# A change to a kernel

A Trainium2 kernel in raw Bass. Each change is traced through the code before it is run; then its result is given, and at the end why.

## The inputs

From the reference program:

~~~python
D_MODEL = 1024
BATCH = 1
SEQ = 512
DEPTH = 1
D_MIX = D_MODEL
ATT_WIDTH = D_MIX // 2
POOL_WIDTH = D_MIX - ATT_WIDTH
HEAD_DIM = 64
N_HEADS = ATT_WIDTH // HEAD_DIM
IDX_HEADS = 4
IDX_DIM = 64
IDX_ROPE_DIM = 32
INDEX_TOPK = 256
POOL_WINDOWS = (2, 4, 8, 16)
N_POOL_GROUPS = len(POOL_WINDOWS)
POOL_CH = POOL_WIDTH // N_POOL_GROUPS
D_FF = 2816
ROPE_THETA = 10000.0
NORM_EPS = 1e-6
Q_BLOCK = 128
IN_SPLITS = (ATT_WIDTH, ATT_WIDTH, ATT_WIDTH, IDX_HEADS * IDX_DIM, IDX_DIM, IDX_HEADS, POOL_WIDTH)
IN_COLS = sum(IN_SPLITS)
GRID_W = 64
CTX_LEN = 256
A_HEADS = 8
A_KV_HEADS = 2
A_GROUPS = A_HEADS // A_KV_HEADS
B_HEADS = 8
B_KV_HEADS = 2
B_GROUPS = B_HEADS // B_KV_HEADS
WINDOW = 128
BLOCK = 128
CONV_WIDTH = 3
LN_EPS = 1e-5
QK_EPS = 1e-6
N_MOD = 6
DEEPNORM_ALPHA = (2.0 * DEPTH) ** 0.25
DEEPNORM_BETA = (8.0 * DEPTH) ** -0.25
OFF_QA = 0
OFF_KA = OFF_QA + A_HEADS * HEAD_DIM
OFF_VA = OFF_KA + A_KV_HEADS * HEAD_DIM
OFF_QB = OFF_VA + A_KV_HEADS * HEAD_DIM
def setup_inputs(seed=0):
    out = dict(first_inputs(seed))
    for name, value in second_inputs(seed + 1).items():
        if name != "x":
            out[name + "_2"] = value
    return out
def setup_inputs(seed=0):
    import zlib
    import numpy as np
    out = dict(_drawn_inputs(seed))
    spreads = {}
    factors = {'ffn1_norm': 4.541,
     'mix_norm': 3.858,
     'q_norm': 8.0,
     'k_norm': 8.0,
     'ffn2_norm': 7.579,
     'ctx_2': 8.0,
     'c_ctx_2': 4.854,
     'b_mod_2': 6.121,
     'b_in_2': 8.0,
     'attn_sink_2': 8.0,
     'q_norm_g_2': 8.0,
     'k_norm_g_2': 8.0,
     'w_branch_a_2': 2.715,
     'w_branch_b_2': 3.194,
     'ln1_b_2': 2.873,
     'conv_b_2': 8.0,
     'ln2_b_2': 2.851}
    for name, (base, spread) in spreads.items():
        noise = np.random.default_rng([zlib.crc32(name.encode()), seed]).standard_normal(out[name].shape)
        drawn = base * np.exp(spread * noise) if base else spread * noise
        out[name] = jnp.asarray(drawn.astype(out[name].dtype))
    for name, factor in factors.items():
        out[name] = (out[name] * factor).astype(out[name].dtype)
    return out
~~~

## The kernel

This version passes the check below. Parts that the changes do not touch are left out, as marked.

~~~python
from contextlib import ExitStack
import numpy as np
import concourse.bass as bass
from concourse import mybir
F32 = mybir.dt.float32
F32R = mybir.dt.float32r
I32 = mybir.dt.int32
ALU = mybir.AluOpType
ACT = mybir.ActivationFunctionType
AX_X = mybir.AxisListType.X
P = 128
D = 1024
S = 512
KT = D // P
ST = S // P
# ... lines 16 to 39 left out
SLOTS = 4
SLAB = 8 * P
# ... lines 42 to 62 left out
    before = np.where(col >= row, np.float32(0), neg)
    after = np.where(col <= row, np.float32(0), neg)
# ... lines 65 to 70 left out
        for where, half in parts:
# ... lines 72 to 84 left out
        self.engine, self.sem, self.n, self.links = engine, sem, 0, 0
# ... lines 86 to 111 left out
def _build(nc, t, stack):
    stages = []
    def stage(name, slabs, width, sources):
# ... lines 115 to 117 left out
        stages.append(dict(name=name, slabs=slabs, width=width, sources=sources, base=base,
# ... lines 119 to 130 left out
    def rows(name, w, first, width, per):
        stage(name, KT // per, per * width, lambda i, j: [
            (0, kview(w)[:, j * per:(j + 1) * per, first:first + width])])
# ... lines 134 to 171 left out
        room, first = where
# ... lines 173 to 181 left out
    actH = at("actH", ("act", 0), KT * S, F32R)
# ... lines 183 to 190 left out
    wL = at("wL", ("low", 0), SLOTS * SLAB, F32R)
# ... lines 192 to 231 left out
        g, first, _ = VEC[name]
# ... lines 233 to 235 left out
    ur = at("ur", ("free", 2 * S), S)
    h = at("h", ("free", 3 * S), S)
    xnat = at("xnat", ("hid", 0), ST * D)
    vec_rows = at("vec_rows", ("hid", ST * D), 4 * P)
    mod_raw = at("mod_raw", ("free", 4 * S), 4096)
    mod_acc = at("mod_acc", ("free", 4 * S + 4096), 1024)
    hcH = [at("hcH0", ("kv", 4 * S), 4 * CTX, F32R), at("hcH1", ("free", 12 * S + 9 * P), 4 * CTX, F32R)]
    hcL = [at("hcL0", ("hid", 6 * S), 4 * CTX, F32R), at("hcL1", ("hid", 14 * S), 4 * CTX, F32R)]
    ctx_nat = at("ctx_nat", ("kv", 0), CT * D)
    tA = at("tA", ("free", 0), S)
    tB = at("tB", ("free", S), S)
    u_pool = at("u_pool", ("free", 2 * S), 4 * S)
    work = at("work", ("free", 6 * S), 9 * P)
    v1 = at("v1", ("free", 6 * S + 9 * P), ST * ATT)
    pool_w = at("pool_w", ("free", 10 * S + 9 * P), 4 * P)
    kctx = at("kctx", ("kv", 0), 4 * P)
    rel = at("rel", ("free", 12 * S + 9 * P), 2 * S)
    qiT = at("qiT", ("hid", 0), 4 * S)
    kiT = at("kiT", ("hid", 4 * S), S)
    rel_room = [at(f"rel_i{n}", ("hid", n * S), S) for n in (5, 6, 7, 11, 12, 13, 14, 15)]
    pi = at("pi", ("hid", KT * S), ST * IDX_COLS)
    q1 = at("q1", ("hid", 0), ST * ATT)
    k1 = at("k1", ("hid", KT * S), ST * ATT)
    qT1 = at("qT1", ("kv", 4 * P), NH * P)
    kT1 = at("kT1", ("act", 0), 4 * S)
    attn1 = at("attn1", ("free", 2 * S), ST * ATT)
    prob1 = [at(f"prob1_{n}", ("act", 8 * S + n * 768), 768) for n in range(3)]
    probT1 = at("probT1", ("act", 8 * S + 3 * 768), 2 * 768)
    prob2A = [at(f"prob2A{n}", (("high", "low")[n // 4], 2 * SLAB + n % 4 * S), S) for n in range(8)]
    prob2B = [at(f"prob2B{n}", ("free", 8 * S + n * S), S) for n in range(4)]
    prob2B += [at(f"prob2B{n + 4}", ("free", 8320 - NKV * (CTX + S) + n * S), S) for n in range(3)]
    prob2B += [at("prob2B7", ("kv", 0), S)]
    total2A = [at(f"total2A{n}", ("free", (ST + n) * S), S) for n in range(4)]
    total2B = [at(f"total2B{n}", ("kv", (n + 1) * S), S) for n in range(2)]
    total2B += [at(f"total2B{n + 2}", ("const", CONST["causal"][0] + n * S), S) for n in range(2)]
    shifted_q = [at(f"shifted_q{n}", ("stats", n * S), S, F32R) for n in range(3)]
    shifted_q += [at("shifted_q3", ("free", ST * 1536), S, F32R)]
    qB0 = at("qB0", ("raw", 3 * SLAB), NH * P, F32R)
    qA1 = at("qA1", ("raw", 2 * SLAB), NH * P, F32R)
    qB1 = at("qB1", ("raw", 0), NH * P, F32R)
    identR = at("identR", ("const", CONST["causal"][0]), P, F32R)
    maskR = at("maskR", ("const", CONST["sin2"][0]), 2 * P, F32R)
    neg_max = sb("neg_max", 20, F32R)
    unit = sb("unit", DH)
    nat = at("nat", ("free", 0), ST * 1536)
    bias2 = at("bias2", ("free", ST * 1536), 1536)
    tC = at("tC", ("free", ST * 1536 + 1536), 640)
    gates = at("gates", ("hid", 0), 16 * S)
    qA = at("qA", ("act", 0), NH * S, F32R)
    qB = at("qB", ("act", NH * S), NH * S, F32R)
    qA0 = at("qA0", ("const", CONST["cos1"][0]), NH * P, F32R)
    attnT = at("attnT", ("free", 0), 8 * S)
    attnL = at("attnL", ("free", 0), 8 * S, F32R)
    mA = at("mA", ("free", 2 * ST * ATT), S)
    mB = at("mB", ("free", 2 * ST * ATT + S), S)
    cg = at("cg", ("free", 0), 2 * S)
    cu = at("cu", ("free", 2 * S), 2 * S)
    h3 = at("h3", ("free", 6 * S), S)
    sq2 = at("sq2", ("free", 4 * S), 2 * S)
    dev = at("dev", ("free", 10 * S), 2 * S)
    early = at("early", ("free", 7 * S), S)
    ln2_gB = at("ln2_gB", ("kv", 0), D)
    ln2_bB = at("ln2_bB", ("kv", D), D)
    out_nat = at("out_nat", ("free", 8 * S), ST * D)
    aff = at("aff", ("free", 8 * S), 2 * HS)
# ... lines 301 to 307 stand in the diff
    late_gate = sem("late_gate")
    table_ready = sem("table_ready")
    v_late, v_block = sem("v_late"), sem("v_block")
    raw_in = [sem(f"raw_in{j}") for j in range(SLOTS)]
    mod_in = [sem(f"mod_in{q}") for q in range(2)]
    cleared = sem("cleared")
    hi_ready = sem("hi_ready")
    lo_ready = sem("lo_ready")
    slab_done = sem("slab_done")
    drained_v, drained_a = sem("drained_v"), sem("drained_a")
    v_step, a_step, p_step = sem("v_step"), sem("a_step"), sem("p_step")
    vec_T, cols_ready = sem("vec_T"), sem("cols_ready")
    gain_in, gain_T, gain_ready = sem("gain_in"), sem("gain_T"), sem("gain_ready")
    xT = sem("xT")
    act_hi = sem("act_hi")
    act_ready = sem("act_ready")
    hid_ready = sem("hid_ready")
    sq_ready = sem("sq_ready")
    acc_done = sem("acc_done")
    row_sum, rn_ready, row_bcast = sem("row_sum"), sem("rn_ready"), sem("row_bcast")
    stat_out = sem("stat_out")
    silu_ready = sem("silu_ready")
    h_ready, h_high = sem("h_ready"), sem("h_high")
    silu_c_ready = sem("silu_c_ready")
    mod_half, mod_sum, mod_cols = sem("mod_half"), sem("mod_sum"), sem("mod_cols")
    ctx_T, ctx_drained, hc_ready = sem("ctx_T"), sem("ctx_drained"), sem("hc_ready")
    kctx_ready = sem("kctx_ready")
    idx_rot, idx_T, idx_cols, idx_keys, idx_qk, idx_rel, idx_rel_used = (sem(n) for n in (
        "idx_rot", "idx_T", "idx_cols", "idx_keys", "idx_qk", "idx_rel", "idx_rel_used"))
    qi_zero = sem("qi_zero")
    scored = sem("scored")
    pooled, pool_mm, pool_hi, pool_lo = sem("pooled"), sem("pool_mm"), sem("pool_hi"), sem("pool_lo")
    k_scaled, k_rot = sem("k_scaled"), sem("k_rot")
    q_scaled, q_rot = sem("q_scaled"), sem("q_rot")
    exp_begun = sem("exp_begun")
    qk_sq, qk_rot, qk_T, qk_out = sem("qk_sq"), sem("qk_rot"), sem("qk_T"), sem("qk_out")
    att_qk, q2_rot, q2_T, q2_hi, q2_lo, k2_hi = (sem(n) for n in ("att_qk", "q2_rot", "q2_T", "q2_hi", "q2_lo", "k2_hi"))
    logit, probs, prob_T, probT_a, probT_v, pv, attn_out = (sem(n) for n in (
        "logit", "probs", "prob_T", "probT_a", "probT_v", "pv", "attn_out"))
    lg_done, lg_max, shift_ready, shift_T, shift_row = (sem(n) for n in (
        "lg_done", "lg_max", "shift_ready", "shift_T", "shift_row"))
    q_copied, sink_diag, tables2 = sem("q_copied"), sem("sink_diag"), sem("tables2")
    turned_qk, prob_ready, step_pv, added_p, added_v = (sem(n) for n in (
        "turned_qk", "prob_ready", "step_pv", "added_p", "added_v"))
    total_done, inverted, values_out = sem("total_done"), sem("inverted"), sem("values_out")
    attn_high, attn_low = sem("attn_high"), sem("attn_low")
    sink_sum, sink_exp = sem("sink_sum"), sem("sink_exp")
    low_zero = sem("low_zero")
    at_T, at_hi, at_lo = sem("at_T"), sem("at_hi"), sem("at_lo")
    gate_ready = sem("gate_ready")
    mean_sum, centred, scaled, shifted = sem("mean_sum"), sem("centred"), sem("scaled"), sem("shifted")
    normed_x, sq_added, act_low = sem("normed_x"), sem("sq_added"), sem("act_low")
    conv_c, conv_act = sem("conv_c"), sem("conv_act")
    fin_T, fin_sum, fin_mean, fin_sq, fin_copy = (sem(n) for n in (
        "fin_T", "fin_sum", "fin_mean", "fin_sq", "fin_copy"))
    ln_var, ln_root, x_second, less_mean = sem("ln_var"), sem("ln_root"), sem("x_second"), sem("less_mean")
    fin_early, early_copy, early_sq = sem("fin_early"), sem("early_copy"), sem("early_sq")
    fin_var, fin_root, fin_gained = sem("fin_var"), sem("fin_root"), sem("fin_gained")
    fin_offset, fin_centred, fin_gained_p = sem("fin_offset"), sem("fin_centred"), sem("fin_gained_p")
    half_done, half_drained = sem("half_done"), sem("half_drained")
    fin_v, gb_in, stored = sem("fin_v"), sem("gb_in"), sem("stored")
    def units1():
        for tile in range(ST):
            for head in range(NH):
                w = P * (tile + 1)
                half = (slice(0, DH), slice(DH, P))[head % 2]
                yield dict(W=w, bank=head % 4,
                           product=(qT1[half, (tile % 2 * 4 + head // 2) * P:][:, 0:P],
# ... lines 376 to 482 left out
        ring, first = (prob2B, STEP_OF[ST, 0]) if wide(T) else (prob2A, 0)
# ... lines 484 to 494 left out
    def result(buf, T):
        tiles = buf[:, T // ST * 4 * S:][:, 0:4 * S].rearrange("p (k s) -> p k s", s=S)
        return tiles[:, :, T % ST * P:(T % ST + 1) * P]
    def added_to(T, s, kv):
        adds = [(t, e, v) for t, e in STEPS2 for v in range(NKV) if added_by_pool(t, e)]
        return adds.index((T, s, kv)) + 1
    def added_by_pool(T, s):
        return 0 < s < last_step(T) if wide(T) else True
    def attended(buf, what, n):
        return tile(buf, n) if what == "tile" else result(buf, n)
    def tile(buf, n, w=S):
        return buf[:, bass.ds(n * w, w)]
    def bank(b, w=512, first=0):
        return ps[:, b, first:first + w]
    def turned(n, branch):
        what, h, q = TURNS2[n]
        own, other = (lower, upper) if branch == 0 else (upper, lower)
        src = ps[own, TURN_BANK[n], :].rearrange("p (m s) -> p m s", m=2 if what == "c" else 4)
        if what == "q":
            into = queries(branch * ST + q, h)
            return src, into[own], into[other], None
        high, low = ((b[:].rearrange("p (v s) -> p v s", v=NKV)) for b in ((kHA, kHB)[branch], (kLA, kLB)[branch]))
        if what == "c":
            return src, high[own, :, 0:CTX], low[own, :, 0:CTX], high[other, :, 0:CTX]
        src = ps[own, TURN_BANK[n], :]
        return src, high[own, h, CTX:], low[own, h, CTX:], high[other, h, CTX:]
    def part(buf, e):
        return buf[:, (e % 2) * S + SQUARED[e][1]:][:, 0:SQUARED[e][2]]
    def half_of(buf, k, half):
        return buf[:, k * S + half * HS:][:, 0:HS]
    def out_block(n):
        return out_nat[:, (n % ST) * D + (n // ST) * 512:][:, 0:512]
    block = stack.enter_context(nc.Block())
    def rotate(E, link, v, tmp, heads, groups, half, cos, sin, last=None):
        w = groups * 2 * half
        x5 = v if groups == 1 else v.rearrange("p h (g r) -> p h g r", g=groups)
        t5 = tmp if groups == 1 else tmp.rearrange("p h (g r) -> p h g r", g=groups)
        s5 = sin if groups == 1 else sin.rearrange("p (g r) -> p g r", g=groups)
        for to, frm in ((0, half), (half, 0)):
            if groups == 1:
                link(E.tensor_tensor(t5[:, :, to:to + half], x5[:, :, frm:frm + half],
                                     s5[:, to:to + half].unsqueeze(1).broadcast_to([P, heads, half]), ALU.mult))
            else:
                link(E.tensor_tensor(t5[:, :, :, to:to + half], x5[:, :, :, frm:frm + half],
                                     s5[:, :, to:to + half].unsqueeze(1).broadcast_to([P, heads, groups, half]),
                                     ALU.mult))
        link(E.tensor_tensor(v, v, cos.unsqueeze(1).broadcast_to([P, heads, w]), ALU.mult))
        ins = E.tensor_tensor(v, v, tmp, ALU.add)
        if last is None:
            link(ins)
        else:
            ins.then_inc(last, 1)
    def gained(n, part, q):
        return ropeT[:, (2 * n + part) * ST * DH + q * DH:][:, 0:DH]
    q_scale = small[:, 128:160]
    def heads(src, q):
        return src[:, q * ATT:(q + 1) * ATT].rearrange("p (h d) -> p h d", h=NH)
    def rotated(E, link, src, n, q, tmp):
        rotate(E, link, heads(src, q), tmp[:].rearrange("p (h d) -> p h d", h=NH), NH, 1, DH // 2,
               gained(n, 0, q), gained(n, 1, q))
    def times_scale(E, src, scales, q):
        return E.tensor_tensor(heads(src, q), heads(src, q),
                               scales[:, q * NH:][:, 0:NH].unsqueeze(2).broadcast_to([P, NH, DH]), ALU.mult)
    @block.sync
    def _(sp):
# ... lines 560 to 570 stand in the diff
            if st["name"] == "merge" and isinstance(i, int) and i == 0 and j >= 2:
                sp.wait_ge(total_done, ST)
                if j == 3:
                    sp.wait_ge(turned_qk, 2 * STEP_OF[ST, last_step(ST)] + 2)
            if st["name"] == "merge" and i == 1 and j == 0:
                sp.wait_ge(turned_qk, 2 * STEP_OF[ST + 1, last_step(ST + 1)] + 2)
            for c, src, *rows in st["sources"](i, j):
                k, n = src.shape[1], src.shape[2]
                dst = raw[rows[0] if rows else slice(0, P), j * SLAB + c * P:j * SLAB + c * P + k * n].rearrange(
                    "p (k n) -> p k n", k=k)
                sp.dma_start(dst, src).then_inc(raw_in[j], 16)
        def slabs(st, first, end):
            def body(i):
                for j in range(SLOTS):
                    slab(st, i, j)
            if st["name"] == "merge":
                for i in range(first, end):
                    body(i)
            else:
                loop(sp, first, end, body)
        for st in stages:
            begun = 0
            if st["name"] == "f1_up0":
                for j in range(1, SLOTS):
                    slab(st, 0, j, first=True)
                begun = 1
                sp.wait_ge(cleared, 1)
                for name, src in vec_sources[1:]:
                    g, first, n = VEC[name]
                    sp.dma_start(vec_rows[first:first + n, g * P:(g + 1) * P],
                                 src.rearrange("(r c) -> r c", c=P)).then_inc(vec_in, 16)
            if st["name"] == "q":
                sp.wait_ge(mod_cols, 7)
                sp.wait_ge(slab_done, stage_of["idx"]["base"])
                sp.dma_start(pool_w[:].rearrange("c (g d) -> c g d", g=4),
                             t["pool_w"][0].rearrange("g c d -> c g d")).then_inc(misc_in, 16)
            if st["name"] == "f2_up2":
                sp.wait_ge(mod_cols, 12)
                sp.dma_start(bias2[:], t["b_in_2"][0:1, 0:1536].broadcast_to([P, 1536])).then_inc(bias_in, 16)
            if st["name"] == "f3_up1":
                sp.wait_ge(slab_done, stage_of["f3_up0"]["base"])
                sp.dma_start(ln2_gB[:], t["ln2_g_2"].broadcast_to([P, D])).then_inc(gb_in, 16)
                sp.dma_start(ln2_bB[:], t["ln2_b_2"].broadcast_to([P, D])).then_inc(gb_in, 16)
            slabs(st, begun, st["its"])
        for n in range(2 * ST):
            q, half = n // 2, n % 2
            sp.wait_ge(fin_v, n + 1)
            sp.dma_start(t["out"][0, q * P:(q + 1) * P, half * 512:(half + 1) * 512],
                         out_nat[:, q * D + half * 512:q * D + half * 512 + 512]).then_inc(stored, 16)
        sp.wait_ge(stored, 16 * 2 * ST)
    @block.gpsimd
    def _(pool):
        nc.gpsimd.memset(vec_rows[:], 0.0).then_inc(cleared, 1)
        nc.gpsimd.memset(ones[:], 1.0 / D).then_inc(cleared, 1)
        nc.gpsimd.memset(zero[:], 0.0).then_inc(cleared, 1)
        nc.gpsimd.memset(unit[:], 1.0).then_inc(cleared, 1)
        nc.gpsimd.memset(neg_max[:].bitcast(F32), 0.0).then_inc(cleared, 1)
        for g, w in enumerate(POOL_WINDOWS):
            nc.gpsimd.memset(inv_w[:, g:g + 1], 1.0 / w).then_inc(cleared, 1)
        def lows(st, i, then=None, slots=range(SLOTS), halves=(0, 1)):
            for j in slots:
                a, w = j * SLAB, st["width"]
                for n, b in [(n, a + n * (w // 2)) for n in halves]:
                    pool.wait_ge(hi_ready, i * 8 + ((st["base"] + j) * 2 + n + 1))
                    nc.gpsimd.tensor_tensor(wL[:, b:b + w // 2], raw[:, b:b + w // 2], wH[:, b:b + w // 2].bitcast(F32),
                                            ALU.subtract).then_inc(lo_ready, 1)
# ... lines 637 to 667 left out
        def zero_halves(buf, w, done):
            heads = buf[:].rearrange("p (a b s) -> p a b s", b=2, s=w)
            G.memset(heads[upper, :, 0, :], 0.0).then_inc(done, 1)
            G.memset(heads[lower, :, 1, :], 0.0).then_inc(done, 1)
            pool.wait_ge(done, 2)
        def normal_low(n):
# ... lines 674 to 676 left out
            G.tensor_tensor(half_of(actL, k, half), aff[:, (n % 2) * HS:][:, 0:HS], half_of(actH, k, half).bitcast(F32),
# ... lines 678 to 698 left out
        def attended_low(what, n):
            pool.wait_ge(attn_high, highs_to(what, n))
            G.tensor_tensor(attended(attnL, what, n), attended(attnT, what, n), attended(actH, what, n).bitcast(F32),
                            ALU.subtract).then_inc(attn_low, 1)
        for st in stages:
# ... lines 704 to 722 left out
            else:
                if st["name"] == "merge":
                    pool.wait_ge(q2_rot, 1)
                    pool.wait_ge(lo_ready, (st["base"]) * 2)
# ... lines 727 to 730 left out
                if st["name"] == "idx":
                    pool.wait_ge(slab_done, stage_of["ctxkv"]["base"])
                    pool.wait_ge(lo_ready, st["base"] * 2)
# ... lines 734 to 778 left out
    def _(pe):
        def product(out, a, b, first, last):
            return nc.tensor.matmul(out, a, b, start=first, stop=last)
        def split_product(out, wh, wl, xh, xl, first, last):
            product(out, wh, xh, first, False)
            product(out, wh, xl, False, False)
            return product(out, wl, xh, False, last)
        def row_sums(n):
            pe.wait_ge(acc_done, ACC_TOTAL[n])
            for q in range(ST):
                mm = product(ps[:, 4, q:q + 1], acc[:, q * P:(q + 1) * P], ones[:, 0:1], True, True)
            mm.then_inc(row_sum, 1)
        def spread_rows(n, b=5):
            pe.wait_ge(rn_ready, n + 1)
            for q in range(ST):
                mm = product(bank(b, P, q * P), rn[:, q:q + 1].broadcast_to([P, P]), ident, True, True)
            mm.then_inc(row_bcast, 1)
        def feature_tiles(name, opH, opL, ready, K=KT, drained=drained_v, after=None, late=None, peel=0, during=None, tail=None,
                          first=None, paired=False):
            st = stage_of[name]
            def body(i, js=range(SLOTS)):
                for j in js:
                    pe.wait_ge(drained, i * 4 + (drain_base[name] + j - 3))
                    for k in range(K):
                        if k in (0, K // 2):
                            pe.wait_ge(lo_ready, i * 8 + ((st["base"] + j) * 2 + (1 if k == 0 else 2)))
# ... lines 805 to 807 left out
                        mm = split_product(bank(j), wH[:, a:a + P], wL[:, a:a + P],
# ... lines 809 to 815 left out
                        after(i, j)
                    if tail and isinstance(i, int):
                        tail(j, K - 1)
                    if late and j == 1 and not (isinstance(i, int) and i == 0):
                        late(i - 1)
            for i in range(peel):
                if i == 0 and first:
                    first()
                elif i == 0 and paired:
                    slab_pair(name, ready, K, after=after)
                    body(0, range(2, SLOTS))
                else:
                    body(i)
            loop(pe, peel, st["its"] - (1 if tail else 0), body)
            if tail:
                body(st["its"] - 1)
        def slab_pair(name, ready, K, after=None):
            st, d0 = stage_of[name], drain_base[name]
            for ks in (range(K - 1), (K - 1,)):
                for j in range(2):
                    for k in ks:
                        if k == 0:
                            pe.wait_ge(lo_ready, (st["base"] + j + 1) * 2)
                            pe.wait_ge(drained_v, d0 + j - 3)
                        if j == 0:
                            pe.wait_ge(ready[0], ready[1] + k + 1)
                        a = j * SLAB + k * P
                        mm = split_product(bank(j), wH[:, a:a + P], wL[:, a:a + P],
                                           hidH[:, k * S:(k + 1) * S], hidL[:, k * S:(k + 1) * S], k == 0, k == K - 1)
                        if k == K - 1:
                            mm.then_inc(slab_done, 1)
                            if after:
                                after(0, j)
        def token_tiles(name, width, bank0, before, after=None, tiles=None, inside=None, bank_free=None):
            st = stage_of[name]
            before()
            for j in range(SLOTS):
                for kk in range(2):
                    k, a = 2 * j + kk, j * SLAB + kk * width
                    pe.wait_ge(lo_ready, (st["base"] + j) * 2 + kk + 1)
                    if tiles is not None:
                        pe.wait_ge(act_ready, tiles + k + 1)
                    for q in range(ST):
                        if bank_free and k == 0:
                            pe.wait_ge(bank_free[0], bank_free[1] + q + 1)
                        xh, xl = (b[:, k * S + q * P:k * S + (q + 1) * P] for b in (actH, actL))
                        o = bank(bank0 + q, width)
                        product(o, xh, wH[:, a:a + width], k == 0, False)
                        product(o, xl, wH[:, a:a + width], False, False)
                        mm = product(o, xh, wL[:, a:a + width], False, k == KT - 1)
                        if name == "v" and k == KT - 1 and q < ST - 1:
                            mm.then_inc(v_block, 1)
                    if inside and kk == 0:
                        inside(j)
                mm.then_inc(slab_done, 1)
                if after:
                    after(j)
        def vector_turns():
            pe.wait_ge(vec_in, VEC_DMAS * 16)
            pe.wait_ge(gain_ready, 1)
            for g in range(4):
                mm = nc.tensor.transpose(bank(7, P, g * P), vec_rows[:, g * P:(g + 1) * P], ident)
            mm.then_inc(vec_T, 1)
        def x_block(k, q):
            return nc.tensor.transpose(bank(X_BANK[k], P, q * P), xnat[:, q * D + k * P:q * D + (k + 1) * P], ident)
# ... lines 881 to 893 stand in the diff
            pe.wait_ge(gain_ready, 1)
            for k in range(4, KT):
                if k == KT - 1:
                    pe.wait_ge(act_ready, 1)
                    pe.wait_ge(drained_v, 1)
                for q in range(ST):
                    mm = x_block(k, q)
                mm.then_inc(xT, 1)
        def first_slabs():
# ... lines 903 to 916 stand in the diff
                mm = split_product(bank(0), wH[:, k * P:(k + 1) * P], wL[:, k * P:(k + 1) * P],
                                   tile(actH, k), tile(actL, k), False, k == KT - 1)
            mm.then_inc(slab_done, 1)
            for j in range(1, SLOTS):
                pe.wait_ge(drained_v, 4 + [X_BANK[m] for m in X_LAST].index(j) + 1)
                for k in range(KT):
                    if k in (0, KT // 2):
                        pe.wait_ge(lo_ready, j * 2 + (1 if k == 0 else 2))
                    a = j * SLAB + k * P
                    mm = split_product(bank(j), wH[:, a:a + P], wL[:, a:a + P],
                                       tile(actH, k), tile(actL, k), k == 0, k == KT - 1)
                    if (j, k) == (1, 3):
                        vector_turns()
                mm.then_inc(slab_done, 1)
                if j == 2:
                    spread_rows(0)
        def natural(n, ks=range(4)):
            half, q = n // ST, n % ST
            for k in ks:
                mm = nc.tensor.transpose(bank(4 + q, P, k * P), x[:, (4 * half + k) * S + q * P:][:, 0:P], ident)
            if 3 in ks:
                mm.then_inc(fin_T, 1)
            if ks == (0, 1):
                mm.then_inc(fin_early, 1)
        def token_halves(name, ready, K, seen, early, hook):
            st, d0 = stage_of[name], drain_base[name]
            slab_pair(name, ready, K)
            for j in range(2, SLOTS):
                pe.wait_ge(lo_ready, (st["base"] + j + 1) * 2)
                pe.wait_ge(drained_v, d0 + j - 3)
                for k in range(K):
                    a = j * SLAB + k * P
                    mm = split_product(bank(j), wH[:, a:a + P], wL[:, a:a + P],
                                       hidH[:, k * S:(k + 1) * S], hidL[:, k * S:(k + 1) * S], k == 0, k == K - 1)
                    early(j, k)
                mm.then_inc(slab_done, 1)
            for half in range(2):
                for j in range(SLOTS):
                    if half == 0:
                        pe.wait_ge(lo_ready, (st["base"] + 4 + j + 1) * 2)
                        pe.wait_ge(drained_v, d0 + j + 1)
                    else:
                        pe.wait_ge(half_drained, seen + j + 1)
                    for k in range(K):
                        a = j * SLAB + k * P
                        mm = split_product(bank(j, HS, half * HS), wH[:, a:a + P], wL[:, a:a + P],
                                           half_of(hidH, k, half), half_of(hidL, k, half), k == 0, k == K - 1)
                        if k == K - 1:
                            mm.then_inc(slab_done if half else half_done, 1)
                        hook(half, j, k)
        def last_down(ready, K):
            d0 = drain_base["f3_down2"]
            def hook(half, j, k):
                if half == 0 and j in (1, 2) and k == K - 1:
                    pe.wait_ge(drained_v, d0 + 4)
                    for q in (2 * j - 2, 2 * j - 1):
                        natural(q)
                if (half, j, k) == (1, 0, 1):
                    pe.wait_ge(fin_sum, ST)
                    pe.wait_ge(half_drained, 2 * 4)
                    for q in range(2):
                        natural(ST + q)
                if (half, j, k) == (1, 2, K - 1):
                    pe.wait_ge(drained_v, d0 + 6)
                    for q in range(2, ST):
# ... lines 982 to 989 left out
        def third_slabs():
            st, d0 = stage_of["f3_up0"], drain_base["f3_up0"]
            for half in range(2):
                for js in ((0, 1, 2), (3,)):
                    for k in range(KT):
                        for j in js:
                            if half == 0 and k == 0:
                                pe.wait_ge(drained_v, d0 + j - 3)
                            if half == 0 and k in (0, KT // 2):
                                pe.wait_ge(lo_ready, (st["base"] + j) * 2 + (1 if k == 0 else 2))
# ... lines 1000 to 1003 left out
                            mm = split_product(bank(j, HS, half * HS), wH[:, a:a + P], wL[:, a:a + P],
                                               half_of(actH, k, half), half_of(actL, k, half), k == 0, k == KT - 1)
# ... lines 1006 to 1016 left out
        def up_down(name, hid0, first_hook, during=None):
            for n, (f0, nf) in enumerate(PARTS_OF[name]):
# ... lines 1019 to 1023 left out
                feature_tiles(f"{name}_up{n}", actH, actL, ready, after=hooked,
# ... lines 1025 to 1050 left out
        def context_turn():
# ... lines 1052 to 1055 left out
            for k in range(KT):
                for q in range(CT):
                    mm = nc.tensor.transpose(bank(4 + k // 2, P, (k % 2) * CTX + q * P),
                                             ctx_nat[:, q * D + k * P:q * D + (k + 1) * P], ident)
# ... lines 1060 to 1070 left out
        for j in range(SLOTS):
            pe.wait_ge(lo_ready, (st["base"] + j + 1) * 2)
            for kk in range(4):
# ... lines 1074 to 1078 left out
                for q in range(CT):
# ... lines 1080 to 1083 left out
                    product(bank(b, 256), xh, wH[:, a:a + 256], k == 0, False)
                    product(bank(b, 256), xl, wH[:, a:a + 256], False, False)
                    mm = product(bank(b, 256), xh, wL[:, a:a + 256], False, k == KT - 1)
# ... lines 1087 to 1092 left out
        def idx_turns():
            pe.wait_ge(idx_rot, ST)
            for q in range(ST):
                a = q * IDX_COLS
                for pair in range(2):
                    nc.tensor.transpose(bank(4 + pair, P, q * P), pi[:, a + pair * P:a + (pair + 1) * P], ident)
                mm = nc.tensor.transpose(ps[0:IDX_DIM, 6, q * P:(q + 1) * P], pi[:, a + 2 * P:a + 2 * P + IDX_DIM], ident)
            mm.then_inc(idx_T, 1)
        def idx_score(n):
# ... lines 1102 to 1109 left out
            product(bank(4 + n % 4, P * (q + 1)), qiT[:, head * S + q * P:][:, 0:P], kiT[:, 0:P * (q + 1)],
                    True, True).then_inc(idx_qk, 1)
        st = stage_of["pool"]
        for j in range(SLOTS):
            pe.wait_ge(lo_ready, (st["base"] + j + 1) * 2)
            pe.wait_ge(drained_v, drain_base["ctxkv"] + j + 1)
            for k in range(KT):
                a = j * SLAB + k * P
                mm = split_product(bank(j), wH[:, a:a + P], wL[:, a:a + P], actH[:, k * S:(k + 1) * S],
# ... lines 1119 to 1133 left out
        def pool_product(g):
# ... lines 1135 to 1142 left out
            product(bank(POOL_BANK[g]), pool_w[:, g * P:(g + 1) * P], u_pool[:, g * S:(g + 1) * S],
                    True, True).then_inc(pool_mm, 1)
        def tile_turn(q):
# ... lines 1146 to 1149 left out
            for src, b in zip((q1, k1), TURN1_BANK[q]):
# ... lines 1151 to 1156 left out
                for pair in range(4):
                    mm = nc.tensor.transpose(bank(b, P, pair * P), src[:, q * ATT + pair * P:][:, 0:P], ident)
# ... lines 1159 to 1183 left out
        def logit_pair(n):
# ... lines 1185 to 1188 left out
            for u in group1[n:n + 2]:
                q, keys = u["product"]
                product(bank(u["bank"], u["W"]), q, keys, True, True).then_inc(att_qk, 1)
# ... lines 1192 to 1203 left out
        def first_attention():
            def values(n):
# ... lines 1206 to 1214 left out
                for b, v in enumerate(u["v"]):
                    mm = product(bank(6 + g % 2, DH, head * DH), probT1[:, (n % 2) * 768 + b * P:][:, 0:P], v,
# ... lines 1217 to 1226 left out
        def logits2(n):
# ... lines 1228 to 1243 left out
            for key, w in pieces:
                out = flat[:, at_col:at_col + w]
                mm = product(out, own, (kHB if wide(T) else kHA)[:, key:key + w], True, True)
# ... lines 1247 to 1259 left out
        def turned_logits(T, e, kv):
# ... lines 1261 to 1274 left out
            product(out, kH[:, a:a + P], queries(T, kv), True, False)
            mm = product(bank(4 + kv), kL[rows, a:a + P], shifted_q[T % 2 * 2 + kv][rows, :], False, m is None)
            if m is not None:
                mm = product(out, maskR[:, m * P:(m + 1) * P], identR[:].unsqueeze(1).broadcast_to([P, 4, P]), False, True)
            mm.then_inc(turned_qk, 1)
        def step_values(T, e):
# ... lines 1281 to 1286 left out
            for kv, half in enumerate((lower, upper)):
                mm = product(ps[half, 7, :], v[:, b * NKV * DH + kv * DH:][:, 0:DH], prob2(T, e, kv)[:],
                             e == 0, e == last_step(T))
            mm.then_inc(step_pv, 1)
        def totals_spread(T):
# ... lines 1292 to 1299 left out
            for kv, half in enumerate((lower, upper)):
                mm = product(ps[half, 6, :], unit[:], total2(T, kv)[:], True, True)
# ... lines 1302 to 1333 left out
        def out1_part(j, ks):
            for k in ks:
# ... lines 1336 to 1338 left out
                mm = split_product(bank(j), wH[:, a:a + P], wL[:, a:a + P],
                                   hidH[:, k * S:(k + 1) * S], hidL[:, k * S:(k + 1) * S], k == 4, k == 3)
            return mm
        def first_out1():
            base = stage_of["out1"]["base"]
            pe.wait_ge(logit, len(group1))
            pe.wait_ge(lo_ready, (base + 1) * 2)
# ... lines 1346 to 1349 left out
            pe.wait_ge(lo_ready, (base + 4) * 2)
# ... lines 1351 to 1395 left out
        def merge_part(j, ks):
            pe.wait_ge(lo_ready, (merge_base + j + 1) * 2)
            for k in ks:
# ... lines 1399 to 1401 left out
                mm = split_product(bank(j + 4 * (k // 4)), wH[:, a:a + P], wL[:, a:a + P],
                                   actH[:, k * S:(k + 1) * S], attnL[:, k * S:(k + 1) * S], k % 4 == 0, k % 4 == 3)
            return mm
        pe.wait_ge(drained_v, drain_base["proj2"])
        feature_tiles("gates", actH, actL, (act_ready, 3 * KT), drained=drained_a, tail=first_turns)
# ... lines 1407 to 1409 left out
        for before in LAST_VALUES[last_step(TILES2 - 1) + 1]:
# ... lines 1411 to 1415 left out
        for j in range(SLOTS):
            pe.wait_ge(lo_ready, (merge_base + 4 + j + 1) * 2)
            pe.wait_ge(drained_v, drain_base["merge"] + j + 1)
            for k in range(KT):
                a = j * SLAB + k * P
                mm = split_product(bank(j + 4 * (k // 4)), wH[:, a:a + P], wL[:, a:a + P],
                                   actH[:, k * S:(k + 1) * S], attnL[:, k * S:(k + 1) * S], k % 4 == 0, k % 4 == 3)
            mm.then_inc(slab_done, 1)
        def provisional_mean(j, k):
# ... lines 1425 to 1428 left out
            product(bank(4), ones[:], acc[:], True, True)
            for q in range(ST):
                mm = product(ps[:, 5, 8 + q:9 + q], acc[:, q * P:(q + 1) * P], ones[:, 0:1], True, True)
            mm.then_inc(mean_sum, 1)
        def moments(half):
            pe.wait_ge(*((drained_v, drain_base["out2"] + KT) if half else (half_drained, 4)))
            pe.wait_ge(sq_added, 4 * (half + 2))
            for q in (2 * half, 2 * half + 1):
                product(ps[:, 5, q:q + 1], acc[:, q * P:(q + 1) * P], ones[:, 0:1], True, True)
                mm = product(ps[:, 5, 4 + q:5 + q], sq[:, q * P:(q + 1) * P], ones[:, 0:1], True, True)
            mm.then_inc(row_sum, 1)
        def spread_moments(half):
            pe.wait_ge(rn_ready, 4 + half)
            for q in (2 * half, 2 * half + 1):
                product(bank(6, P, q * P), rn[:, q:q + 1].broadcast_to([P, P]), ident, True, True)
                mm = product(bank(7, P, q * P), ln_mean[:, q:q + 1].broadcast_to([P, P]), ident, True, True)
# ... lines 1445 to 1450 left out
    def _(act):
# ... lines 1452 to 1463 left out
        def split(st, i, j):
            if st is None:
                return
            a, w = j * SLAB, st["width"]
            act.wait_ge(raw_in[j], i * (16 * st["dmas"]) + 16 * (st["raw"] + st["dmas"]))
# ... lines 1469 to 1498 left out
        for k in range(KT):
            act.wait_ge(xT, k + 1)
            nc.scalar.activation(tile(actH, k), bank(X_BANK[k]), ACT.Copy, scale=gain0[:, k:k + 1]).then_inc(act_hi, 1)
            if k == 0:
                half_of_first_slab(0, first_in)
            if k == 3:
                half_of_first_slab(1, raw_in[0])
        for j in range(1, SLOTS):
            split(stage_of["f1_up0"], 0, j)
        for n in range(2 * ST):
# ... lines 1509 to 1511 left out
            nc.scalar.activation((sq, rB)[n % 2][:], xnat[:, q * D + half * 512:][:, 0:512], ACT.Square,
# ... lines 1513 to 1540 left out
        def normed(name, gain, acc0):
            def drain(i, j):
                m = i * 4 + j
                act.wait_ge(drained_v, i * 4 + (drain_base[name] + j + 1))
                nc.scalar.activation(tile(actH, m), tile(x, m), ACT.Copy, scale=col(gain, m)).then_inc(act_hi, 1)
# ... lines 1546 to 1562 left out
        def token_stage(name, bank0, into, width, wait=None, first=None, order=range(ST)):
# ... lines 1564 to 1573 left out
            for q in order:
                if name == "v":
                    act.wait_ge(v_block, q + 1)
                nc.scalar.activation(into[:, q * width:(q + 1) * width], bank(bank0 + q, width), ACT.Copy,
# ... lines 1578 to 1660 left out
        def modulated(i, j):
            m = i * 4 + j
            act.wait_ge(drained_v, i * 4 + (drain_base["f2_down2"] + j + 1))
            nc.scalar.activation(tile(actH, m), tile(x, m), ACT.Identity, scale=modc[:, bass.ds(m + 8, 1)],
# ... lines 1665 to 1680 left out
        def last_gates(i):
# ... lines 1682 to 1685 left out
            act.wait_ge(lo_ready, merge["base"] * 2)
# ... lines 1687 to 1699 left out
            act.wait_ge(lo_ready, (merge["base"] + 1) * 2)
# ... lines 1701 to 1733 left out
        def attended_high(what, n):
            act.wait_ge(attn_out, GROUPS1 + (ST if what == "tile" else n + 1))
            nc.scalar.activation(attended(actH, what, n), attended(attnT, what, n), ACT.Copy).then_inc(attn_high, 1)
# ... lines 1737 to 1787 left out
        def affine(n):
# ... lines 1789 to 1792 left out
            for into, done in ((aff[:, (n % 2) * HS:][:, 0:HS], shifted), (half_of(actH, k, half), act_hi)):
                nc.scalar.activation(into, half_of(x, k, half), ACT.Identity, scale=ln_col[:, k:k + 1],
                                     bias=ln_col[:, KT + k:KT + k + 1]).then_inc(done, 1)
# ... lines 1796 to 1849 left out
        def squared(n, first=0):
# ... lines 1851 to 1854 left out
            nc.scalar.activation(tile(sq2, p % 2)[:, first:], src, ACT.Square, scale=D ** -0.5,
                                 bias=ssq[:, 8 + q:9 + q], accum_out=ssq[:, 32 + n:33 + n]).then_inc(fin_sq, 1)
        def squared_early(q):
            nc.scalar.activation(early[:, q % 2 * 256:][:, 0:256], bank(4 + q, 256), ACT.Square, scale=D ** -0.5,
# ... lines 1859 to 1862 left out
        def deviation(pair):
            act.wait_ge(fin_var, pair + 1)
            nc.scalar.activation(small[:, 16 + 2 * pair:18 + 2 * pair], small[:, 2 * pair:2 * pair + 2],
# ... lines 1866 to 1893 left out
    def _(dve):
# ... lines 1895 to 1929 left out
        def x_low(k):
            dve.wait_ge(act_hi, k + 1)
            V.scalar_tensor_tensor(tile(actL, k), bank(X_BANK[k]), gain0[:, k:k + 1], tile(actH, k).bitcast(F32),
# ... lines 1933 to 1950 left out
        link(V.tensor_scalar(small[:, 0:ST], small[:, 0:ST], 1.0 / D, RMS_EPS, ALU.mult, ALU.add))
# ... lines 1952 to 2016 left out
        def last_down(name, scale, gain, act0, hi0, sq0, acc0):
            st, d0 = stage_of[name], drain_base[name]
            link(V.memset(acc[:], 0.0))
            def body(i):
                for j in range(SLOTS):
# ... lines 2022 to 2026 left out
                    V.scalar_tensor_tensor(tile(actL, m), tile(x, m), col(gain, m), tile(actH, m).bitcast(F32),
# ... lines 2028 to 2143 left out
        def pick(q, first=0, end=TOPK // 8):
# ... lines 2145 to 2177 left out
        def rest_of_v(n):
            if n == 1:
                pick(3, 5, 6)
                for q, (done, count) in ((1, (v_block, 2)), (3, (slab_done, stage_of["v"]["base"] + SLOTS))):
                    dve.wait_ge(done, count)
# ... lines 2183 to 2314 left out
        def modulated(i):
            for j in range(SLOTS):
# ... lines 2317 to 2323 left out
                V.tensor_tensor(tile(actL, m), h[:], tile(actH, m).bitcast(F32), ALU.subtract).then_inc(act_ready, 1)
# ... lines 2325 to 2551 left out
        def turned_sum(q, first, into, done):
            V.tensor_tensor_reduce(out=out_block(ST + q)[:, first:first + 256], in0=bank(4 + q, 256, first),
                                   in1=zero[:, 0:1].broadcast_to([P, 256]), scale=1.0, scalar=0.0, op0=ALU.add, op1=ALU.add,
                                   accum_out=into[:, q:q + 1]).then_inc(done, 1)
        def early_sums():
# ... lines 2557 to 2562 left out
            link(V.scalar_tensor_tensor(c_half[:, two], rest[:, two], 1.0 / D, c_half[:, two], ALU.mult, ALU.add))
# ... lines 2564 to 2566 left out
        def final_mean(pair):
            two = slice(2 * pair, 2 * pair + 2)
            link(V.scalar_tensor_tensor(md[:, two], rest[:, two], 1.0 / D, c_half[:, two], ALU.mult, ALU.add))
            V.tensor_tensor(mean_off[:, two], c_neg[:, two], md[:, two], ALU.subtract).then_inc(fin_offset, 1)
            link(V.tensor_tensor(m2[:, two], md[:, two], md[:, two], ALU.mult))
            dve.wait_ge(fin_sq, 4 * pair + 2)
            link(V.scalar_tensor_tensor(m2[:, two], squares[0][:, two], LN_EPS, m2[:, two], ALU.add, ALU.subtract))
        def final_var(pair):
            two = slice(2 * pair, 2 * pair + 2)
            dve.wait_ge(fin_sq, 4 * pair + 4)
            V.tensor_tensor(var[:, two], m2[:, two], squares[1][:, two], ALU.add).then_inc(fin_var, 1)
            dve.wait_ge(fin_var, pair + 1)
# ... lines 2579 to 2585 left out
        def final_root(pair):
            two = slice(2 * pair, 2 * pair + 2)
            y, v, a = rn[:, two], var[:, two], small[:, 64:66]
            dve.wait_ge(fin_root, pair + 1)
            link(V.reciprocal(y, small[:, 16 + 2 * pair:18 + 2 * pair]))
# ... lines 2591 to 2604 left out
        link(V.tensor_scalar(c_neg, total, -2.0 / D, None, ALU.mult))
        link(V.tensor_scalar(c_half, total, -1.0 / D, None, ALU.mult))
        V.tensor_scalar(c_bias, total, -2.0 * D ** -1.5, None, ALU.mult).then_inc(fin_mean, 1)
# ... lines 2608 to 2638 left out
        for half in range(2):
# ... lines 2640 to 2645 left out
def kernel(**inputs):
# ... lines 2647 to 2656 left out
    t["out"] = nc.dram_tensor("out_0", (1, S, D), F32, kind="ExternalOutput").ap()
# ... lines 2658 to 2660 left out
~~~

## The check

Each version is built for the chip and then run in the instruction-level simulator with its race detector on. The run must end, and the outputs must be finite and agree with the reference within bounds. A version can fail by a data race, a semaphore race, a deadlock, NaN or inf, wrong values, a read of memory that it has not written, or a refusal by the build. The simulator fills memory that was never written with NaN and refuses most reads of bytes that still belong to an earlier tile.

## Change 1, to the kernel above

~~~diff
--- before.py
+++ after.py
@@ -301,7 +301,7 @@
     ps = stack.enter_context(nc.psum_tensor("ps", [P, 8, 512], F32))
     def sem(name):
         return stack.enter_context(nc.semaphore(name))
-    x_in = [sem(f"x_in{n}") for n in range(2 * ST)]
+    x_in = [sem(f"x_in{n}") for n in range(3 * ST)]
     first_in = sem("first_in")
     vec_in, const_in, misc_in, ctx_in, bias_in = sem("vec_in"), sem("const_in"), sem("misc_in"), sem("ctx_in"), sem("bias_in")
     tables_in = sem("tables_in")
@@ -560,11 +560,17 @@
         def first_half_slab(half, done):
             src = stages[0]["sources"](0, 0)[0][1][:, 4 * half:4 * half + 4, :]
             sp.dma_start(raw[:, half * 512:half * 512 + 512].rearrange("p (k n) -> p k n", k=4), src).then_inc(done, 16)
-        for half in range(2):
-            for q in range(ST):
-                sp.dma_start(xnat[:, q * D + half * 512:][:, 0:512],
-                             t["x"][0, q * P:(q + 1) * P, half * 512:(half + 1) * 512]).then_inc(x_in[half * ST + q], 16)
-            first_half_slab(half, (first_in, raw_in[0])[half])
+        def x_part(q, first, width, done):
+            sp.dma_start(xnat[:, q * D + first:][:, 0:width],
+                         t["x"][0, q * P:(q + 1) * P, first:first + width]).then_inc(done, 16)
+        for q in range(ST):
+            x_part(q, 0, 256, x_in[q])
+        first_half_slab(0, first_in)
+        for q in range(ST):
+            x_part(q, 256, 256, x_in[2 * ST + q])
+        for q in range(ST):
+            x_part(q, 512, 512, x_in[ST + q])
+        first_half_slab(1, raw_in[0])
         def slab(st, i, j, first=False):
             if not first:
                 sp.wait_ge(lo_ready, (i * 4 + (st["base"] + j - 3)) * 2)
@@ -881,13 +887,14 @@
         pe.wait_ge(const_in, 16)
         pe.wait_ge(gain_in, 16)
         nc.tensor.transpose(bank(1, KT), vec_rows[0:KT, 0:P], ident[0:KT, 0:KT]).then_inc(gain_T, 1)
-        for q in range(ST - 1):
-            pe.wait_ge(x_in[q], 16)
-            for k in range(4):
-                x_block(k, q)
-        pe.wait_ge(x_in[ST - 1], 16)
-        for k in range(4):
-            x_block(k, ST - 1).then_inc(xT, 1)
+        def x_pair(pair):
+            for q in range(ST):
+                pe.wait_ge(x_in[2 * ST * pair + q], 16)
+                for k in (2 * pair, 2 * pair + 1):
+                    mm = x_block(k, q)
+                    if q == ST - 1:
+                        mm.then_inc(xT, 1)
+        x_pair(0)
         def second_x_half():
             for q in range(ST):
                 pe.wait_ge(x_in[ST + q], 16)
@@ -903,14 +910,18 @@
             pe.wait_ge(hi_ready, 1)
             for k in range(4):
                 a, xh, xl = k * P, tile(actH, k), tile(actL, k)
+                if k == 2:
+                    x_pair(1)
+                    pe.wait_ge(lo_ready, 1)
+                    for early in range(2):
+                        product(bank(0), wL[:, early * P:(early + 1) * P], tile(actH, early), False, False)
                 pe.wait_ge(act_hi, k + 1)
                 product(bank(0), wH[:, a:a + P], xh, k == 0, False)
                 pe.wait_ge(act_ready, k + 1)
                 product(bank(0), wH[:, a:a + P], xl, False, False)
+            for k in range(2, 4):
+                product(bank(0), wL[:, k * P:(k + 1) * P], tile(actH, k), False, False)
             second_x_half()
-            pe.wait_ge(lo_ready, 1)
-            for k in range(4):
-                product(bank(0), wL[:, k * P:(k + 1) * P], tile(actH, k), False, False)
             pe.wait_ge(lo_ready, 2)
             for k in range(4, KT):
                 pe.wait_ge(act_ready, k + 1)
~~~

### Trace

1. Hunks in order.
 - `x_in` grows from 8 to 12 semaphores.
 - The sync queue's opening loads become 4 DMAs of columns 0:256, half slab 0, 4 DMAs of 256:512, 4 of 512:1024, then half slab 1. These touch `xnat`, `raw`, `x_in[0..11]`, `first_in` and `raw_in[0]`.
 - The PE's opening four-block transposes become `x_pair(0)`, touching the banks `X_BANK[0..1]` and `xT`.
 - In `first_slabs`, `x_pair(1)`, a `lo_ready` wait and two `wL` products go in at k=2. Two more `wL` products follow the loop, and the old block of four after `second_x_half` goes. These touch bank 0, `X_BANK[2..3]`, `wL` and `actH`.

2. Space. No buffer is added. The printed semaphore declarations come to under 200 with the four more, below the 256 on the core that the Trainium skill's overview gives, of which some are reserved.

3. Do the DMAs cover `xnat`? `x_part(q, first, width, done)` writes `xnat[:, q * D + first:][:, 0:width]` from rows q of `x`, columns `first:first + width`. For q=0 the ranges are 0:256, 256:512 and 512:1024; for q=3 they are 3072 plus the same. They are disjoint, complete and of equal shape on both sides. Semaphores are `x_in[q]` = 0..3, `x_in[2 * ST + q]` = 8..11 and `x_in[ST + q]` = 4..7, one DMA each, so 16 can be met only by that DMA's full completion. The Trainium skill's DMA page asks for exactly this, one semaphore per DMA in flight. The half slabs still increment `first_in` and `raw_in[0]` once each.

4. Do the transposes wait for the right bytes? Block k reads columns k*128 to k*128+127 of row tile q. `x_pair(0)` waits `x_in[0 + q]` and reads k=0,1, columns 0:256. `x_pair(1)` waits `x_in[2 * ST * 1 + q]` = 8..11 and reads k=2,3, columns 256:512. `second_x_half` waits `x_in[ST + q]` = 4..7 and reads k=4..7, columns 512:1024. All match.

5. `xT` counts. In `x_pair(0)` only q=3 increments: k=0 gives 1, k=1 gives 2. In `x_pair(1)`, k=2 gives 3 and k=3 gives 4. `second_x_half` then gives 5..8. ScalarE's `act.wait_ge(xT, k + 1)` therefore still maps to block k. PE matmuls complete in program order, so the increment on q=3 covers q=0..2 of that bank.

6. Does another engine read `xnat` on the strength of the old meaning of `x_in[q]`, the whole first 512 columns? ScalarE squares `xnat[:, q * D + half * 512:][:, 0:512]`; its own wait lies in left-out lines. That loop comes after `for k in range(KT): act.wait_ge(xT, k + 1)` on the same queue. Passing `xT` 8 means the PE had passed all twelve `x_in` waits. So the order holds whatever the hidden wait is. A VectorE read of `xnat` is not printed.

7. Deadlock around k=0,1. The PE waits `hi_ready` 1. ScalarE passes `xT` 1, writes `actH` 0, and then runs `half_of_first_slab(0, first_in)`, whose DMA waits on nothing. `act_hi` 1 lets `x_low(0)` run, giving `act_ready` 1. For k=1, `xT` 2 is already there, so `act_hi` 2 and `act_ready` 2 follow. At k=2 ScalarE waits for `xT` 3, and the PE issues `x_pair(1)` before its own `act_hi` 3 wait. No cycle appears in the printed lines. VectorE's loop around `x_low` is left out; a wait there on `xT` 3 before `x_low(1)` would close a cycle, but `x_low` itself waits only for `act_hi` k+1.

8. The earlier `pe.wait_ge(lo_ready, 1)`. Pool's `lows` waits `hi_ready` 0*8 + (0*2+0+1) = 1 for slot 0, half 0, then writes `wL[:, 0:512]` and increments. `hi_ready` 1 comes after ScalarE's k=0, so this wait does not need `xT` 3. The call for the first stage lies in left-out lines; nothing printed makes it depend on later PE work. It sits after `x_pair(1)`, so ScalarE can go on meanwhile.

9. Are the operands ready for the moved products? `early` = 0,1 reads `wL[:, 0:256]` (covered by `lo_ready` 1) and `actH` tiles 0,1 (`act_hi` 2 passed at k=1). The later `for k in range(2, 4)` reads `wL[:, 256:512]`, the same half, and `actH` 2,3 after `act_hi` 4. Those four are the same set as the removed four, none lost or doubled. The `lo_ready` 2 wait before k=4 remains.

10. Accumulation in bank 0. Only `k == 0` starts the group, over all 512 columns; all others carry False, and the last k=7 product stops it. The transposes in between clear bits in their own banks. Can `X_BANK[2]` or `X_BANK[3]` be bank 0? The table is left out. `second_x_half` already transposes in the middle of this group. `pe.wait_ge(drained_v, 4 + [...].index(j) + 1)` ties banks 1..3 to late tiles.

11. Bank collisions. `x_pair(1)` now writes `X_BANK[3]` while ScalarE and VectorE may read `X_BANK[2]`. Only k=7 takes a reuse guard, `act_ready` 1 and `drained_v` 1, which fits seven distinct banks for k=0..6. Previously, too, k=1..3 at the last q were written while bank `X_BANK[0]` could already be read, with no guard. The gain transpose's bank 1 is guarded by `gain_ready` only before k≥4, and k=0..3 carried no such guard earlier either; the table deciding it is unseen.

12. Names. `early` becomes local to `first_slabs` and hides the SBUF tensor there; the printed body uses it only as the loop index. `x_pair` is defined beside `second_x_half`, so it is in scope, and its `k` and `mm` are its own.

13. Weighing. No fault was found. The riskiest new access is the `wL` read at k=2 together with delayed `xT` 3. It is closed by `pe.wait_ge(lo_ready, 1)`, whose producer needs only `hi_ready` 1. The remaining risk is a hidden wait in VectorE or Pool that would make a deadlock. The forecast is a pass.

Verdict before the run: it passes the check (chance of passing: 86 in 100).

### Result

The version passed the check.

## Why change 1 passed

A near version failed with a semaphore race:

~~~text
SemaphoreRace: PE (I-3022) waits for semaphore $100 x_in0 >= 16, which can be met by SP (I-166) (incremented it to 16) and also by SP (I-171) (incremented it to 32): on hardware the wait may pass after either.
~~~

From that version to this one:

~~~diff
--- before.py
+++ after.py
@@ -302,5 +302,5 @@
     def sem(name):
         return stack.enter_context(nc.semaphore(name))
-    x_in = [sem(f"x_in{n}") for n in range(2 * ST)]
+    x_in = [sem(f"x_in{n}") for n in range(3 * ST)]
     first_in = sem("first_in")
     vec_in, const_in, misc_in, ctx_in, bias_in = sem("vec_in"), sem("const_in"), sem("misc_in"), sem("ctx_in"), sem("bias_in")
@@ -568,5 +568,5 @@
         first_half_slab(0, first_in)
         for q in range(ST):
-            x_part(q, 256, 256, x_in[q])
+            x_part(q, 256, 256, x_in[2 * ST + q])
         for q in range(ST):
             x_part(q, 512, 512, x_in[ST + q])
@@ -890,5 +890,5 @@
         def x_pair(pair):
             for q in range(ST):
-                pe.wait_ge(x_in[q], 16 * pair + 16)
+                pe.wait_ge(x_in[2 * ST * pair + q], 16)
                 for k in (2 * pair, 2 * pair + 1):
                     mm = x_block(k, q)
~~~

The easiest place to break was the split of the first 512 columns of each row tile of `x` into two DMAs in flight together. Nothing on the sync queue waits between them, and the PE waits for the first alone, so they need separate semaphores.

In the near version both used `x_in[q]`, and the PE waited for 16 and then 32. The message names the pair for `x_in0`: the wait `>= 16` "can be met by SP (I-166) (incremented it to 16) and also by SP (I-171) (incremented it to 32)". By the printed order these are likely the columns 0:256 and 256:512 loads of q=0: five DMAs apart, four row tiles and one half slab.

Here the second load increments `x_in[2 * ST + q]`, and the PE waits `pe.wait_ge(x_in[2 * ST * pair + q], 16)`: 0..3 for pair 0 and 8..11 for pair 1. `3 * ST` gives twelve, and 4..7 stay with the columns 512:1024. Each is incremented by one DMA, so 16 means that DMA is complete.

The rule that decides is the message's, that no other increment may meet the wait unless it is ordered after the wait or after the increments that the wait counted. The Trainium skill's DMA page gives the reason on hardware: two DMAs in flight on one semaphore can fill each other's count, so each needs its own where a wait counts only the first.

The trace in hindsight. Steps 3 and 4 decided it: they gave one semaphore to each DMA and matched 0..3, 8..11 and 4..7 to the blocks read, which is the fault of the near version closed.

Steps 7, 8, 10 and 11 leaned on left-out lines: the VectorE loop around `x_low`, the first call of `lows`, and `X_BANK`. The pass settles for the simulator that no hidden wait deadlocks and that the race detector reported no race. Step 13 ranked the `wL` read and the delayed `xT` 3 as the riskiest; the near run shows that the `x_in` count was the closer danger.

To carry over. When one load is split into several DMAs in flight together, check that each has its own semaphore, or that a wait separates them, before trusting waits for 16 and then 32 on a shared one.
